# A change to a kernel

A Trainium2 kernel in raw Bass. Each change is traced through the code before it is run; then its result is given, and at the end why.

## The inputs

From the reference program:

~~~python
D_MODEL = 1024
BATCH = 1
SEQ = 512
DEPTH = 1
D_MIX = D_MODEL
HEAD_DIM = 64
ATTN_HEADS = (D_MIX // 2) // HEAD_DIM
ATTN_DIM = ATTN_HEADS * HEAD_DIM
CONV_DIM = D_MIX - ATTN_DIM
CONV_K = 3
IDX_HEADS = 8
IDX_DIM = 64
IDX_SCALE = (IDX_DIM ** -0.5) * (IDX_HEADS ** -0.5)
TOPK_KEYS_MAX = 256
QUERY_BLOCK = 128
ROPE_THETA = 500000.0
ROPE_DIM = HEAD_DIM // 4
N_EXPERTS = 64
TOP_K_EXPERTS = 8
EXPERT_DIM = 256
SHARED_DIM = 256
ROUTED_SCALE = 2.5
DISPATCH_BLOCK = 128
EPS = 1e-6
IN_SPLITS = (CONV_DIM, CONV_DIM, CONV_DIM, ATTN_DIM, ATTN_DIM, ATTN_DIM,
             IDX_HEADS * IDX_DIM, IDX_DIM, IDX_HEADS)
IN_COLS = sum(IN_SPLITS)
DEPTH_2 = 2
CHUNK = 64
Q_BLOCK = 128
N_MIXERS = 2
N_A = (DEPTH_2 + 1) // 2
N_B = DEPTH_2 // 2
MLA_HEADS = 8
MLA_NOPE = 128
MLA_ROPE = 64
MLA_V = 128
MLA_Q_RANK = 384
MLA_KV_RANK = 256
MLA_IN = MLA_Q_RANK + MLA_KV_RANK + MLA_ROPE
ROPE_THETA_2 = 10000.0
DIFF_HEADS = 8
DIFF_HEAD_DIM = 64
DIFF_V = 2 * DIFF_HEAD_DIM
def setup_inputs(seed=0):
    out = dict(first_inputs(seed))
    for name, value in second_inputs(seed + 1).items():
        if name != "x":
            out[name + "_2"] = value
    return out
def setup_inputs(seed=0):
    import zlib
    import numpy as np
    out = dict(_drawn_inputs(seed))
    spreads = {}
    factors = {'q_norm_g': 8.0,
     'k_norm_g': 8.0,
     'kidx_norm_g': 5.12,
     'mla_g_q_2': 8.0,
     'mla_g_kv_2': 8.0,
     'diff_lam_k1_2': 2.908,
     'diff_lam_q2_2': 56.472,
     'diff_lam_k2_2': 200.0,
     'diff_g_sub_2': 70.75}
    for name, (base, spread) in spreads.items():
        noise = np.random.default_rng([zlib.crc32(name.encode()), seed]).standard_normal(out[name].shape)
        drawn = base * np.exp(spread * noise) if base else spread * noise
        out[name] = __import__('jax').numpy.asarray(drawn.astype(out[name].dtype))
    for name, factor in factors.items():
        out[name] = (out[name] * factor).astype(out[name].dtype)
    return out
~~~

## The kernel

This version passes the check below. Parts that the changes do not touch are left out, as marked.

~~~python
from contextlib import ExitStack
import numpy as np
import concourse.bass as bass
from concourse import mybir
ALU = mybir.AluOpType
ACT = mybir.ActivationFunctionType
AX_X = mybir.AxisListType.X
F32 = mybir.dt.float32
F32R = mybir.dt.float32r
I32 = mybir.dt.int32
P = 128
D = 1024
# ... lines 13 to 24 left out
CW = 1024
# ... lines 26 to 75 left out
def build(nc, wstream, wada, cvec, consts, cols, rbias, positions, wexp, wrouter, xT, out, first=True, second=True):
    with ExitStack() as ctx:
        sems = {}
        def sem(name):
            if name not in sems:
                sems[name] = ctx.enter_context(nc.semaphore(name))
            return sems[name]
# ... lines 83 to 95 left out
        HTl = sb("HTl", [P, DT, S], F32R)
        K = sb("K", [P, CONST_N])
        C = sb("C", [P, COL_N])
        cond = sb("cond", [P, 48])
        amul = sb("amul", [P, 16])
        small = sb("small", [P, 3, 16])
        sq = sb("sq", [P, 2, S])
        SQ_AT = nc.sbuf_base - 8 * S
        rstd = sb("rstd", [P, S])
        lamc = sb("lamc", [P, 8])
        ARENA = 23 * 1024
        arena = sb("arena", [P, ARENA])
        def place(name, shape, at, dt=F32):
            n = int(np.prod(shape[1:]))
            assert at + n <= ARENA, (name, at, n)
            return nc.alloc_sbuf_tensor_at(name, shape, dt, offset=ARENA_AT + 4 * at)
        ARENA_AT = nc.sbuf_base - 4 * ARENA
        PS = ctx.enter_context(nc.psum_tensor("PS", [P, 8, 512], F32))
        def const(name):
            a, n = CONST_AT[name]
            return K[:, a:a + n]
        def col(name, i=0):
            a = COL_AT[name][0] + i
            return C[:, a:a + 1]
        programs = {"pe": [], "act": [], "dve": [], "pool": [], "sp": []}
        def stage(engine):
            def add(f):
                programs[engine].append(f)
                return f
            return add
        raw_arrived = [sem(f"raw_arrived{i}") for i in range(RING)]
        split_high, split_done, chunk_used = sem("split_high"), sem("split_done"), sem("chunk_used")
        bank_free = [sem("bank_free0"), sem("bank_free1")]
        unit_done = sem("unit_done")
        expert_arrived = [sem(f"expert_arrived{j}") for j in range(ER // 2)]
        eraw = place("eraw", [P, ER, CW], 11264)
        def landed(ci):
            if EXPERT0 <= ci < EXPERT1:
                j = ci - EXPERT0
                return eraw[:, ER_PLACE[j % ER], :], expert_arrived[j % ER // 2], j // ER + 1, ER
            r = ci if ci < EXPERT0 else ci - 6 * E
            return raw[:, r % RING, :], raw_arrived[r % RING], r // RING + 1, RING
        def expert_pair(j, ci):
            return (eraw[:, ER_PLACE[j]:ER_PLACE[j] + 2, :].rearrange("p c n -> p (c n)"),
                    wstream[bass.ds(ci, 2)].rearrange("c p n -> (c p n)").rearrange("(p n) -> p n", p=P))
        def split_act(act, ci, more=0):
            src, arrived, turn, ring = landed(ci)
            act.wait_ge(arrived, 16 * turn + more * 16 // ring)
            act.wait_ge(chunk_used, ci + 1 + more)
            nc.scalar.activation(wh[:, ci % RING, :], src, ACT.Copy).then_inc(split_high, 1)
        def split_dve(dve, ci, more=0):
            src = landed(ci)[0]
            dve.wait_ge(split_high, ci + 1 + more)
            nc.vector.tensor_tensor(wl[:, ci % RING, :], src, wh[:, ci % RING, :].bitcast(F32),
                                    ALU.subtract).then_inc(split_done, 1)
        if first:
            ada_w = place("ada_w", [P, 4, CW], 8192)
            ada_wa = place("ada_wa", [P, 2, CW], 5120)
            ada_wb = place("ada_wb", [P, 10, CW], 13312)
            ada_k = [ada_wb[:, a // 2, a % 2 * 512:a % 2 * 512 + 512] for a in range(DT)]
            ada_t = [ada_wb[:, 4 + a, :] for a in range(6)] + [ada_wa[:, a, :] for a in range(2)]
            ada_g = place("ada_g", [P, 8, CW], 0)
            ada_in = [sem(f"ada_in{i}") for i in range(4)]
            shift_in, scale_in = sem("shift_in"), [sem("scale_in0"), sem("scale_in1")]
            csil = sb("csil", [P, DT])
            ADA_HOOK = [2, 2, 2, 3, 3, 3, 4, 4, 4, 5, 5, 6, 6, 7, 8, 9] + list(range(10, 18))
            ada_used = sem("ada_used")
            x_in = [sem(f"x_in{i}") for i in range(4)]
            csilb = place("csilb", [P, D], 12288)
            CS = place("CS", [P, 2, S], 4096)
            TM = place("TM", [P, S], 7168)
            TMI = place("TMI", [P, S], 7680, I32)
            adac = sb("adac", [P, ADA_CHUNKS])
        TURNS0 = 5 if first else 1
        @stage("sp")
        def _(sp):
            if first:
                sp.dma_start(K[:, 0:CONST_EARLY], consts[:, 0:CONST_EARLY]).then_inc(sem("consts_in"), 16)
                for g in range(4):
                    sp.dma_start(X[:, 2 * g:2 * g + 2, :], xT[:, 2 * g:2 * g + 2, :]).then_inc(x_in[g], 16)
# ... lines 176 to 183 stand in the diff
                    sp.dma_start(raw[:, c, :], wstream[c]).then_inc(raw_arrived[c], 16)
            sp.dma_start(K[:, CONST_EARLY:CONST_N], consts[:, CONST_EARLY:CONST_N]).then_inc(sem("consts_late"), 16)
            if first:
                for c in range(4):
                    sp.wait_ge(ada_used, 9 + c)
                    sp.dma_start(ada_w[:, c, :], wada[16 + c]).then_inc(ada_in[c], 16)
                for c in range(RING, 36):
                    sp.wait_ge(split_done, c + 1 - RING)
                    sp.dma_start(raw[:, c % RING, :], wstream[c]).then_inc(raw_arrived[c % RING], 16)
                    for n in range(4, 24):
                        if ADA_HOOK[n - 4] + 5 == c:
                            sp.wait_ge(ada_used, 12 + n - 3)
                            sp.dma_start(ada_w[:, n % 4, :], wada[16 + n]).then_inc(ada_in[n % 4], 16)
        @stage("pool")
        def _(pool):
            pool.sem_inc(chunk_used, RING)
            pool.sem_inc(sem("more_used"), ER)
            pool.sem_inc(sem("more_xt"), 1)
            pool.sem_inc(sem("more_y"), 1)
            pool.sem_inc(sem("more_sent"), 2)
            pool.sem_inc(bank_free[0], 1)
            pool.sem_inc(bank_free[1], 1)
        @stage("act")
        def _(act):
            act.dma_start(TMI[:], positions).then_inc(sem("pos_in"), 16)
            act.dma_start(C[:], cols).then_inc(sem("consts_in"), 16)
            act.dma_start(csilb[:], cvec).then_inc(sem("c_in"), 16)
            act.wait_ge(sem("consts_in"), 32)
            nc.scalar.activation(csil[:], C[:, COL_AT["c"][0]:COL_AT["c"][0] + DT], ACT.Silu).then_inc(sem("csil"), 1)
            act.wait_ge(sem("c_in"), 16)
            nc.scalar.activation(csilb[:], csilb[:], ACT.Silu).then_inc(sem("csil"), 1)
        def first_splits():
            @stage("act")
            def _(act):
                for c in range(AHEAD):
                    split_act(act, c)
            @stage("dve")
            def _(dve):
                for c in range(AHEAD):
                    split_dve(dve, c)
        unit_at = [0]
        inner_at = [0]
        finished = {}
        passed_act, passed_pool = sem("passed_act"), sem("passed_pool")
        passed_pe = passed_dve = passed_sp = sem("passed")
        def three_pass(o, lh, ll, rh, rl, start, stop):
            nc.tensor.matmul(o, lh, rh, start=start, stop=False)
            nc.tensor.matmul(o, lh, rl, start=False, stop=False)
            return nc.tensor.matmul(o, ll, rh, start=False, stop=stop)
        def linear(name, pattern, loops, units, rhs, evac_act, evac_dve, act_incs=None, before=(), extra_dve=None,
                   ready=None, chunk0=None, rhs_u=None, extra_pe=None, extra_act=None, k_ready=None, late_pe=None):
            c0 = CHUNK_AT[name] if chunk0 is None else chunk0
            u0 = unit_at[0]
            unit_at[0] += units * loops
            n = len(pattern)
            inner = [t[0] for tiles in pattern for t in tiles[:-1] if t[4]]
            for x, u in enumerate(inner):
                finished[u0 + u] = (unit_done, inner_at[0] + x + 1, len(inner))
            for c, tiles in enumerate(pattern):
                if tiles[-1][4]:
                    finished[u0 + tiles[-1][0]] = (chunk_used, c0 + c + 1 + RING, n)
            inner_at[0] += len(inner) * loops
            assert units % 2 == 0 or loops == 1
            assert loops == 1 or n % RING == 0
            last_of = {}
            for c, tiles in enumerate(pattern):
                for t in tiles:
                    if t[4]:
                        last_of.setdefault(c, []).append(t[0])
            def bank(u):
                return (u0 + u) % 2
            def looped(eng, body):
                if loops == 1:
                    body(0)
                else:
                    with eng.Fori(0, loops) as i:
                        body(i)
            @stage("pe")
            def _(pe):
                if ready:
# ... lines 264 to 673 left out
                    split_act(act, c0 + c + AHEAD)
                    if extra_act:
                        extra_act(act, c)
                act.wait_ge(chunk_used, c0 + chunks + RING)
                if free:
                    act.wait_ge(*free)
                for tb in range(NB):
                    nc.scalar.activation(dst(tb), PS[:, banks[tb], :], ACT.Copy).then_inc(evac, 1)
            @stage("dve")
            def _(dve):
                for c in range(chunks):
                    split_dve(dve, c0 + c + AHEAD)
                    if extra_dve:
                        extra_dve(dve, c)
            return (evac, e0 + NB)
        def plain(dst_of, units):
            def a(act, u, i, b, g):
                pass
            def d(dve, u, i, b, g):
                unit_wait(dve, g, i, units)
                nc.vector.tensor_scalar(dst_of(u, i), PS[:, b, :], 1.0, None, ALU.mult).then_inc(bank_free[b], 1)
            return a, d
        def residual(units, scale=None, gate=None):
            def a(act, u, i, b, g):
                pass
            def d(dve, u, i, b, g):
                unit_wait(dve, g, i, units)
                x = X[:, i * units + u, :]
                if gate is not None:
                    nc.vector.scalar_tensor_tensor(out=x, in0=PS[:, b, :], scalar=gate(u), in1=x,
                                                   op0=ALU.mult, op1=ALU.add).then_inc(bank_free[b], 1)
                else:
                    nc.vector.scalar_tensor_tensor(out=x, in0=x, scalar=scale, in1=PS[:, b, :],
                                                   op0=ALU.mult, op1=ALU.add).then_inc(bank_free[b], 1)
            return a, d
        def gated(name, loops, sg, a_, ah, al, pairs, units, gate=None, down=None, g0=None):
            per = 2 * pairs if down is None else units // down
            reps = 1 if down is None else down
            (s_sg, sg0), (s_f, f0), (s_h, h0), (s_l, l0) = (
                tally("hidden_" + x, reps * pairs * loops) for x in ("silu", "full", "high", "rest"))
            def role(u):
                return u // per, u % per
            def pair_no(u):
                r, v = role(u)
                return r * pairs + v // 2
            def a(act, u, i, b, g):
                r, v = role(u)
                if v >= 2 * pairs:
                    return
                n = pair_no(u)
                if v % 2 == 0:
                    unit_wait(act, g, i, units)
                    if f0 + n > 0:
                        act.wait_ge(s_f, i * (reps * pairs) + (f0 + n))
                    nc.scalar.activation(sg[:, n % 2, :], PS[:, b, :], ACT.Silu)
                    act.drain().then_inc(s_sg, 1)
                    act.sem_inc(bank_free[b], 1)
                else:
                    act.wait_ge(s_f, i * (reps * pairs) + (n + 1 + f0))
                    act.sem_inc(passed_act, 1)
                    nc.scalar.activation(ah(n, i), a_[:, n % 2, :], ACT.Copy).then_inc(s_h, 1)
            def d(dve, u, i, b, g):
                r, v = role(u)
                if v >= 2 * pairs or v % 2 == 0:
                    return
                n = pair_no(u)
                dve.wait_ge(s_sg, i * (reps * pairs) + (n + 1 + sg0))
                unit_wait(dve, g, i, units)
                nc.vector.tensor_tensor(a_[:, n % 2, :], sg[:, n % 2, :], PS[:, b, :], ALU.mult).then_inc(bank_free[b], 1)
                dve.drain()
                if gate is not None:
                    gate(dve, r, v // 2, i, a_[:, n % 2, :], s_f)
                else:
                    dve.sem_inc(s_f, 1)
                dve.wait_ge(s_h, i * (reps * pairs) + (n + 1 + h0))
                nc.vector.tensor_tensor(al(n, i), a_[:, n % 2, :], ah(n, i).bitcast(F32), ALU.subtract).then_inc(s_l, 1)
            return a, d, s_l, l0
        HF = place("HF", [P, DT, S], 0)
        if first:
            def ada(dve, w, a):
# ... lines 754 to 764 stand in the diff
            c2 = float(np.float32(np.floor((two_pi - c1) * 2 ** 12) / 2 ** 12))
            c3 = float(np.float32(np.floor((two_pi - c1 - c2) * 2 ** 20) / 2 ** 20))
            c4 = float(np.float32(two_pi - c1 - c2 - c3))
            PI = 3.1415925
            def rope_angles(dve):
                dve.wait_ge(sem("pos_in"), 16)
                t, r, s_ = TM[:], CS[:, 1, :], CS[:, 0, :]
                nc.vector.tensor_copy(t, TMI[:])
                dve.wait_ge(sem("consts_in"), 32)
                dve.drain()
                nc.vector.tensor_scalar(r, t, const("inv_freq"), None, ALU.mult)
                dve.drain()
                nc.vector.tensor_scalar(t, r, 1.0 / two_pi, None, ALU.mult)
                dve.drain()
                nc.vector.tensor_scalar(t, t, 12582912.0, None, ALU.add)
                dve.drain()
                nc.vector.tensor_scalar(t, t, -12582912.0, None, ALU.add)
                dve.drain()
                for cc in (c1, c2, c3, c4):
                    nc.vector.scalar_tensor_tensor(out=r, in0=t, scalar=-cc, in1=r, op0=ALU.mult, op1=ALU.add)
                    dve.drain()
                nc.vector.tensor_scalar(s_, r, float(np.pi / 2), None, ALU.add)
                dve.drain()
                nc.vector.tensor_scalar(t, s_, float(np.pi), float(-two_pi), ALU.is_gt, ALU.mult)
                dve.drain()
                nc.vector.tensor_tensor(s_, s_, t, ALU.add)
                nc.vector.tensor_scalar(r, r, PI, -PI, ALU.min, ALU.max)
                dve.drain()
                nc.vector.tensor_scalar(s_, s_, PI, -PI, ALU.min, ALU.max)
                dve.drain().then_inc(sem("ang"), 1)
            ones_in = sem("consts_in")
            (n_sq, q0), (n_used, us0) = tally("norm_squares", DT), tally("norm_squares_used", DT)
            n_root, rt0 = tally("norm_root", 1)
            (n_mul, ml0), (n_high, hg0) = tally("norm_scaled", DT), tally("norm_high", DT)
            norm_out, no0 = tally("norm_out", DT)
            @stage("pe")
            def _(pe):
                pe.wait_ge(ones_in, 32)
                for m in range(DT):
                    pe.wait_ge(n_sq, q0 + m + 1)
                    nc.tensor.matmul(PS[:, 7, :], const("ones"), sq[:, m % 2, :], start=m == 0,
                                     stop=m == DT - 1).then_inc(n_used, 1)
                pe.wait_ge(sem("csil"), 1)
                pe.wait_ge(shift_in, 16)
                for m in range(4):
                    for kt in range(DT):
                        mm = nc.tensor.matmul(PS[:, 4, m:m + 1], ada_k[kt][:, m * P:(m + 1) * P], csil[:, kt:kt + 1],
                                              start=kt == 0, stop=kt == DT - 1)
                mm.then_inc(sem("shifts"), 1)
            @stage("act")
            def _(act):
                act.preload_act_table_set("natural_log_exp_and_others")
                for m in range(DT):
                    if m % 2 == 0:
                        act.wait_ge(x_in[m // 2], 16)
                    if m >= 2:
                        act.wait_ge(n_used, us0 + m - 1)
                    nc.scalar.activation(sq[:, m % 2, :], Xm(m), ACT.Square).then_inc(n_sq, 1)
                act.wait_ge(n_used, us0 + DT)
                nc.scalar.activation(rstd[:], PS[:, 7, :], ACT.Ln, bias=const("eps6"), scale=1.0 / D)
                act.drain()
                nc.scalar.activation(rstd[:], rstd[:], ACT.Exp, scale=-0.5).then_inc(n_root, 1)
                act.wait_ge(sem("ang"), 1)
                nc.scalar.activation(CS[:, 0, :], CS[:, 0, :], ACT.Sin)
                nc.scalar.activation(CS[:, 1, :], CS[:, 1, :], ACT.Sin)
                act.drain().then_inc(sem("sin"), 1)
                for c in range(2):
                    split_act(act, c)
                for m in range(DT):
                    act.wait_ge(n_mul, ml0 + m + 1)
                    nc.scalar.activation(Hh(m), HF[:, m, :], ACT.Identity, bias=cond[:, m:m + 1],
                                         scale=1.0).then_inc(n_high, 1)
                    if m == 0:
                        split_act(act, 2)
            @stage("dve")
            def _(dve):
                rope_angles(dve)
                dve.wait_ge(sem("csil"), 2)
# ... lines 843 to 855 stand in the diff
                nc.vector.tensor_tensor(cond[:, 8:16], adac[:, 8:16], C[:, a + 8:a + 16], ALU.add)
                dve.drain()
                g = COL_AT["norm1_g"][0]
                nc.vector.scalar_tensor_tensor(out=amul[:, 0:8], in0=cond[:, 8:16], scalar=1.0, in1=C[:, g:g + 8],
                                               op0=ALU.add, op1=ALU.mult)
                dve.wait_ge(sem("shifts"), 1)
                nc.vector.tensor_tensor(cond[:, 0:4], PS[:, 4, 0:4], C[:, a:a + 4], ALU.add)
                nc.vector.tensor_tensor(cond[:, 4:8], adac[:, 4:8], C[:, a + 4:a + 8], ALU.add)
                dve.drain()
                dve.wait_ge(n_root, rt0 + 1)
                def scaled(m):
                    nc.vector.scalar_tensor_tensor(out=HF[:, m, :], in0=Xm(m), scalar=amul[:, m:m + 1], in1=rstd[:],
                                                   op0=ALU.mult, op1=ALU.mult).then_inc(n_mul, 1)
                scaled(0)
                split_dve(dve, 0)
                for m in range(DT):
                    if m + 1 < DT:
                        scaled(m + 1)
                    dve.wait_ge(n_high, hg0 + m + 1)
                    nc.vector.scalar_tensor_tensor(out=Hl(m), in0=HF[:, m, :], scalar=cond[:, m:m + 1],
                                                   in1=Hh(m).bitcast(F32), op0=ALU.add, op1=ALU.subtract).then_inc(norm_out, 1)
                    if m == 0:
                        split_dve(dve, 1)
                split_dve(dve, 2)
            Q1 = place("Q1", [P, 4, S], 0)
            K1 = place("K1", [P, 4, S], 2048)
            V1 = place("V1", [P, NB, 512], 4096)
            SELM = place("SELM", [P, NB, S], 6144)
            Oh = place("Oh", [P, 4, S], 8192, F32R)
            Ol = place("Ol", [P, 4, S], 10240, F32R)
            Pta = sq
            QI = place("QI", [P, 4, S], 13312)
            CVl = place("CVl", [P, 4, S], 13312, F32R)
            KI = place("KI", [P, S], 15360)
            WIT = place("WIT", [P, S], 15872)
            S2a = place("S2a", [P, 2, 1, S], 15360)
            U = place("U", [P, S], 16384)
            GT = place("GT", [P, S], 16896)
            SC = place("SC", [P, 3, S], 17408)
            Ea = place("Ea", [P, 3, 1, S], 17408)
            ACC = place("ACCI", [P, 3, S], 18944)
            CVh = place("CVh", [P, 4, S], 20480, F32R)
            CVT = place("CVT", [P, S], 22528)
            WI = place("WI", [P, NB, 8], 23040)
            M8 = place("M8", [P, 8], 23072)
            RS = place("RS", [P, 2, NB, 2], 23080)
            RW = place("RW", [P, S], 22528)
            heads_in, in0 = tally("head_gain", 14)
            (summed, sm0), (rooted, ro0), (inverted, ve0) = (tally("head_" + x, 9) for x in ("sums", "root", "squares"))
            (turned, tu0), (roped, rp0) = tally("head_rotated", 13), tally("head_done", 13)
            def source(u):
                return KI[:] if u == 0 else WIT[:] if u == 1 else QI[:, u - 2, :] if u < 6 else K1[:, u - 6, :] if u < 10 \
                    else Q1[:, u - 10, :]
            def normed(u):
                return 0 if u == 0 else u - 5
            def roped_at(u):
                return 0 if u == 0 else u - 1
            def in1_evac(act, u, i, b, g):
                unit_wait(act, g, i, 14)
                if u == 0 or u >= 6:
                    n = normed(u)
                    if n >= 2:
                        act.wait_ge(summed, sm0 + n - 1)
                    nc.scalar.activation(sq[:, n % 2, :], PS[:, b, :], ACT.Square)
                    gain = col("ki_g") if u == 0 else col("k_g") if u < 10 else col("q_g")
                    nc.scalar.activation(source(u), PS[:, b, :], ACT.Identity, bias=const("zero"),
                                         scale=gain).then_inc(bank_free[b], 1)
                else:
                    nc.scalar.activation(source(u), PS[:, b, :], ACT.Copy).then_inc(bank_free[b], 1)
                act.drain().then_inc(heads_in, 1)
            def sums(pe, u):
                n = normed(u)
                pe.wait_ge(heads_in, in0 + u + 1)
                if n:
                    pe.wait_ge(rooted, ro0 + n)
                for tb in range(NB):
                    mm = nc.tensor.matmul(PS[:, 4, 8 * (n % 2) + 2 * tb:8 * (n % 2) + 2 * tb + 2],
                                          sq[:, n % 2, tb * P:(tb + 1) * P], const("headones")[:, 0:P:HD],
                                          start=True, stop=True)
                mm.then_inc(summed, 1)
# ... lines 936 to 1192 left out
            def _(sp):
                sp.wait_ge(*heads_out)
                for g in range(2):
                    sp.dma_start(ada_g[:, 4 * g:4 * g + 4, :], wada[40 + 4 * g:44 + 4 * g].rearrange("c p n -> p c n")
                                 ).then_inc(ada_in[g], 16)
# ... lines 1198 to 2518 left out
def kernel(**inputs):
# ... lines 2520 to 2522 left out
    arrays = {
        "wstream": stream(a),
        "wada": ada_chunks(a["w_ada"][0]),
# ... lines 2526 to 2541 left out
~~~

## The check

Each version is built for the chip and then run in the instruction-level simulator with its race detector on. The run must end, and the outputs must be finite and agree with the reference within bounds. A version can fail by a data race, a semaphore race, a deadlock, NaN or inf, wrong values, a read of memory that it has not written, or a refusal by the build. The simulator fills memory that was never written with NaN and refuses most reads of bytes that still belong to an earlier tile.

## Change 1, to the kernel above

~~~diff
--- before.py
+++ after.py
@@ -176,8 +176,9 @@
                 sp.dma_start(ada_wb[:, 0:4, :], wada[0:4].rearrange("c p n -> p c n")).then_inc(shift_in, 16)
                 sp.dma_start(ada_wb[:, 4:8, :], wada[4:8].rearrange("c p n -> p c n")).then_inc(scale_in[0], 16)
                 sp.dma_start(ada_wb[:, 8:10, :], wada[8:10].rearrange("c p n -> p c n")).then_inc(scale_in[1], 16)
-                sp.dma_start(ada_wa[:], wada[10:12].rearrange("c p n -> p c n")).then_inc(scale_in[1], 16)
-                sp.dma_start(ada_w[:], wada[12:16].rearrange("c p n -> p c n")).then_inc(ada_in[0], 16)
+                sp.dma_start(ada_wa[:], wada[10:12].rearrange("c p n -> p c n")).then_inc(sem("scale_late"), 16)
+                for c in range(4):
+                    sp.dma_start(ada_w[:, c, :], wada[12 + c]).then_inc(ada_in[c], 16)
                 for c in range(2):
                     sp.dma_start(raw[:, c, :], wstream[c]).then_inc(raw_arrived[c], 16)
                 for c in range(2, RING):
@@ -754,11 +755,11 @@
                 nc.vector.scalar_tensor_tensor(out=w, in0=w, scalar=1.0, in1=csilb[:], op0=ALU.mult, op1=ALU.mult,
                                                accum_out=adac[:, a:a + 1]).then_inc(ada_used, 1)
             def ada_late(dve, n):
-                dve.wait_ge(ada_in[n % 4], 16 * (n // 4 + 1 + (1, 0, 0, 0)[n % 4]))
+                dve.wait_ge(ada_in[n % 4], 16 * (n // 4 + 2))
                 ada(dve, ada_w[:, n % 4, :], 16 + n)
             def ada_gate(dve, n):
                 if n % 4 == 0:
-                    dve.wait_ge(ada_in[n // 4], 16 * (8 if n == 0 else 7))
+                    dve.wait_ge(ada_in[n // 4], 16 * 8)
                 ada(dve, ada_g[:, n, :], 40 + n)
             two_pi = 2 * np.pi
             c1 = 6.25
@@ -843,13 +844,14 @@
                 dve.wait_ge(scale_in[0], 16)
                 for a in range(4):
                     ada(dve, ada_t[a], 8 + a)
-                dve.wait_ge(scale_in[1], 32)
+                dve.wait_ge(scale_in[1], 16)
                 for a in range(4, 6):
                     ada(dve, ada_t[a], 8 + a)
+                dve.wait_ge(sem("scale_late"), 16)
                 for a in range(6, 8):
                     ada(dve, ada_t[a], 8 + a)
-                dve.wait_ge(ada_in[0], 16)
                 for a in range(4, 8):
+                    dve.wait_ge(ada_in[a - 4], 16)
                     ada(dve, ada_w[:, a - 4, :], a)
                 dve.wait_ge(ada_used, 12)
                 a = COL_AT["b_ada"][0]
~~~

### Trace

1. The diff, hunk by hunk.
 - Hunk 1 (SP queue): the load of `ada_wa` moves from `scale_in[1]` to a new semaphore `sem("scale_late")`. The single load `ada_w[:]` from `wada[12:16]` on `ada_in[0]` becomes four loads, `ada_w[:, c, :]` from `wada[12 + c]` on `ada_in[c]`.
 - Hunk 2 (DVE helpers): `ada_late` waits `16 * (n // 4 + 2)` for every residue; `ada_gate` waits `16 * 8` on both semaphores.
 - Hunk 3 (DVE): `scale_in[1]` is waited at 16, `scale_late` at 16 before tiles 6 and 7, and `ada_in[a - 4]` at 16 inside the loop over `a` in 4..7.

2. New name: `sem("scale_late")`. `sem(name)` creates it with `ctx.enter_context(nc.semaphore(name))` on first call. Whether that call happens inside a stage function run later matters only for the order of creation; `sem("consts_late")` is used the same way inside the SP stage, and `sem("ang")`, `sem("shifts")` inside DVE and PE stages. The dictionary gives SP and DVE the same object. The semaphore starts at 0 if fresh, is incremented once by 16 and waited at 16. The count of semaphores rises by one; the Trainium skill gives 256 per NeuronCore. The printed names plus the unseen ones cannot be totalled, since lines 936 to 1192 and others are left out. No printed line suggests the limit is near.

3. `scale_in[1]`: the printed increments are now one, for `ada_wb[:, 8:10, :]`. Which tiles does it cover? `ada_t = [ada_wb[:, 4 + a, :] for a in range(6)] + [ada_wa[:, a, :] for a in range(2)]`. Tiles 0..3 are `ada_wb` 4..7, under `scale_in[0]` at 16. Tiles 4 and 5 are `ada_wb` 8 and 9, under `scale_in[1]` at 16. Tiles 6 and 7 are `ada_wa` 0 and 1, under `scale_late`. With one DMA per semaphore, 16 can only mean that DMA in full: per the Trainium skill's DMA page, only the full 16 means all data landed. Correct coverage.

4. `ada_w` early loads. `ada_w` is `[P, 4, CW]` at 8192. `ada_w[:, c, :]` is `[128, 1024]`. What is the shape of `wada[12 + c]`? The later `sp.dma_start(ada_w[:, c, :], wada[16 + c])` has the identical form, so the shape matches. Contents: before, `wada[12:16].rearrange("c p n -> p c n")` put chunk 12+c in slot c; after, the same.
 Address space: words 8192..12287. `csilb` is at 12288, `ada_wb` at 13312, `ada_wa` 5120..7167, `TM` 7168, `TMI` 7680..8191. No overlap with a different early tile. `HF` covers 0..4095.

5. The DVE loop for `a` in 4..7: wait `ada_in[a - 4]` at 16, then `ada(dve, ada_w[:, a - 4, :], a)`. Slot 0..3 matched to semaphore 0..3. The first increment of each semaphore is this load. Could a second load on the same semaphore be in flight at the same time, so that 16 is met by mixed increments? The next load on `ada_in[c]` is behind `sp.wait_ge(ada_used, 9 + c)`.

6. `ada_used` count. `ada` increments by 1 per call. The order is: tiles 8..15 (8 calls, values 1..8), then `a = 4..7` (values 9..12). So `ada_used >= 9 + c` means the call on slot c has completed, which itself followed `ada_in[c] >= 16`. The second load of slot c therefore issues after the wait at 16 on `ada_in[c]` has passed and the read has ended. Neither a WAR hazard nor a mixed wait. The DVE `wait_ge(ada_used, 12)` still fits 12 calls.

7. Does the SP queue block on anything new? The four loads have no wait of their own. SP proceeds to raw loads (`raw[:, c, :]` for c below `RING`), then consts, then `ada_used` waits at 9..12. Those depend on DVE, which depends on `scale_in`, `scale_late`, `ada_in` issued earlier in the same queue, and on `csil` from ACT. No cycle.

8. `ada_late`, n in 0..23. Increments on `ada_in[r]` after the early one at 16:
 - The second loop gives slot c for `wada[16 + c]`: 32. That is n = c, n // 4 = 0, and the wait is 16 * 2 = 32. Agrees.
 - For n = 4: slot 0, third load, 48; wait 16 * (1 + 2) = 48.
 - For n = 23: slot 3, n // 4 = 5; loads are 1 + 1 + 5 = 7, 112; wait 16 * 7 = 112.
 Before, slot 0 had the early load (hence the 1 in `(1, 0, 0, 0)`) and the others did not; now all have it. Agrees for all residues.

9. Are all loads for n = 4..23 issued? `ADA_HOOK[n - 4] + 5 == c` with c in `RING`..35; hooks run 2..17 over the printed indexes 0..19, so c is 7 or more. `ADA_HOOK` has 16 + 8 = 24 entries; index 19 is 13, c = 18. This is unchanged. Each waits `ada_used >= 12 + n - 3`: for n = 4, 13, the call n = 0 (calls 13.. being n = 0..). So slot n % 4's call n - 4 is number 12 + n - 4 + 1 = 12 + n - 3. The reload of a slot follows its read, and that read followed the wait on the earlier count, so successive waits on `ada_in[r]` are each ordered before the next increment.

10. `ada_gate`. Gate loads are on `ada_in[g]`, g = 0, 1, for `ada_g[:, 4 * g:4 * g + 4, :]`. Totals before them: `ada_in[0]` gets the early load, the n = 0 load, and n = 4, 8, 12, 16, 20: 7 loads, 112. `ada_in[1]` now gets the same: early, n = 1, 5, 9, 13, 17, 21: 7, 112. The gate adds one: 128 = 16 * 8 for both. The former 7 for index 1 was 6 + 1. Agrees. With n = 0 and n = 4, `n // 4` picks 0 and 1, covering `ada_g` 0..3 and 4..7. No semaphore 2 or 3 is waited here.

11. Is the gate load ordered after the last `ada_late` waits on `ada_in[0]` and `ada_in[1]`? It stands behind `sp.wait_ge(*heads_out)`. The calls of `ada_late` are in left-out lines; the diff does not move them. For index 1 the relation is the same as for index 0 in kind: last late load of slot 1 is n = 21, one call after n = 20. The hook list has index 20..23 at 14..17, so late calls run within the first projection's chunks. The placement of `heads_out` relative to n = 21 is unseen, and no printed line contradicts it.

12. Are there other readers of the changed semaphores? `shift_in` is untouched. PE reads `ada_k` from `ada_wb` 0..3 under `shift_in`. `ada_in` is read only in the printed helpers. A left-out user could hold a hardcoded count, but both helpers, the only printed waits besides the loop, were shifted together.

13. `adac` columns: the wait for `a = 4..7` writes columns 4..7, read by `cond[:, 4:8]` after `wait_ge(ada_used, 12)`; unchanged. In `ada` the product overwrites `w`, so a reload of that slot waits on `ada_used` as in step 6.

14. Weighing. The riskiest new accesses are the reads of `ada_w` slots 1 to 3 and the recounted waits; `dve.wait_ge(ada_in[a - 4], 16)` with `sp.wait_ge(ada_used, 9 + c)` closes the first, and steps 8 and 10 close the counts at 112 and 128. Splitting the shared `scale_in[1]` leaves one DMA per waited value. The forecast is that the version passes; the residue is in unseen late calls.

Verdict before the run: it passes the check (chance of passing: 93 in 100).

### Result

The version passed the check.

## Why change 1 passed

A near version failed with a semaphore race:

~~~text
SemaphoreRace: Activation (I-7251) waits for semaphore $127 x_in3 >= 16, which can be met by SP (I-14951) (incremented it to 16) and also by SP (I-14955) (incremented it to 32): on hardware the wait may pass after either.
~~~

From that version to this one:

~~~diff
--- before.py
+++ after.py
@@ -177,5 +177,5 @@
                 sp.dma_start(ada_wb[:, 4:8, :], wada[4:8].rearrange("c p n -> p c n")).then_inc(scale_in[0], 16)
                 sp.dma_start(ada_wb[:, 8:10, :], wada[8:10].rearrange("c p n -> p c n")).then_inc(scale_in[1], 16)
-                sp.dma_start(ada_wa[:], wada[10:12].rearrange("c p n -> p c n")).then_inc(x_in[3], 16)
+                sp.dma_start(ada_wa[:], wada[10:12].rearrange("c p n -> p c n")).then_inc(sem("scale_late"), 16)
                 for c in range(4):
                     sp.dma_start(ada_w[:, c, :], wada[12 + c]).then_inc(ada_in[c], 16)
@@ -848,5 +848,5 @@
                 for a in range(4, 6):
                     ada(dve, ada_t[a], 8 + a)
-                dve.wait_ge(x_in[3], 32)
+                dve.wait_ge(sem("scale_late"), 16)
                 for a in range(6, 8):
                     ada(dve, ada_t[a], 8 + a)
~~~

The place most easily broken is the new home for the `ada_wa` load's completion. A semaphore that two unordered DMAs share can reach a waited value below their total by a mixture of their increments; the Trainium skill's DMA page says so of two DMAs in flight on one semaphore. The line that keeps it right is `sp.dma_start(ada_wa[:], ...).then_inc(sem("scale_late"), 16)`, waited by `dve.wait_ge(sem("scale_late"), 16)`: one load, one wait.

The near version put that load on `x_in[3]`. ACT waits `act.wait_ge(x_in[m // 2], 16)` at m = 6 for the X load of g = 3, and SP issued the `ada_wa` load later with nothing between that waits for ACT or for the g = 3 load. The message names this: Activation's wait for `x_in3 >= 16` could be met by SP (I-14951) or SP (I-14955). Likely these are the g = 3 load and the `ada_wa` load.

The four `ada_in[c]` loads stay sound because the next increment of each stands behind `sp.wait_ge(ada_used, 9 + c)`, reached only after DVE passed `ada_in[a - 4]` at 16. The recounted waits agree: 16 * (n // 4 + 2) for late chunks, 16 * 8 for both gate loads.

On a chip. No chip run of this version is shown, and a pass in the simulator leaves that open.

The trace in hindsight. The forecast was right. Steps 3, 5 and 6 decided it: one DMA per waited value, and reuse of `ada_in[c]` held behind `ada_used`. Step 9 is false where it says that the hooks run 2..17 over the indexes 0..19: those entries of `ADA_HOOK` run 2..13, and 14..17 stand at the indexes 20..23; its c = 18 for index 19 is right. Step 12 is false where it says that `ada_in` is read only in the printed helpers: the loop over `a` in 4..7 waits on it too, as its next sentence allows. Recounted: slot 0 and slot 1 each get 1 + 1 + 5 = 7 loads, 112, then 128. Step 2 (semaphore total) and step 11 (placement of `heads_out` against the late calls) rested on left-out lines; the pass settles both for the simulator.

To carry over. When a DMA's completion is moved to another semaphore, check that each increment on that semaphore that a wait does not count is ordered after that wait or after the increments that the wait counts; a dedicated semaphore closes this, and every later count on the old and new ones must be redone.
